# A change to a kernel

A Trainium2 kernel in Tile. Each change is traced through the code before it is run; then its result is given, and at the end why.

## The inputs

From the reference program:

~~~python
D_MODEL = 1024
BATCH = 1
SEQ = 512
DEPTH = 2
GROUP_WIDTH = D_MODEL // 2
FOX_HEAD_DIM = 64
FOX_HEADS = GROUP_WIDTH // FOX_HEAD_DIM
FOX_BLOCK = 128
FOX_F_BIAS_INIT = 3.0
GDN_HEAD_DIM = 128
GDN_HEADS = GROUP_WIDTH // GDN_HEAD_DIM
GDN_CHUNK = 64
SHORT_CONV = 4
HGRN_EXPAND = 128
HGRN_HEAD_DIM = 128
HGRN_HEADS = GROUP_WIDTH // HGRN_HEAD_DIM
HGRN_CHUNK = 64
M2_HEAD_DIM = 64
M2_HEADS = GROUP_WIDTH // M2_HEAD_DIM
M2_GROUPS = 2
M2_STATE = 128
M2_CHUNK = 128
D_FF = 2816
FFN_CONV = 3
NORM_EPS = 1e-6
HGRN_KW = HGRN_HEADS * HGRN_EXPAND
M2_BC = M2_GROUPS * M2_STATE
EVEN_SPLITS = [GROUP_WIDTH, GROUP_WIDTH, GROUP_WIDTH, FOX_HEADS, 3 * GROUP_WIDTH, GDN_HEADS, GDN_HEADS]
EVEN_IN = sum(EVEN_SPLITS) + GROUP_WIDTH
ODD_SPLITS = [HGRN_KW, HGRN_KW, GROUP_WIDTH, GROUP_WIDTH, GROUP_WIDTH, GROUP_WIDTH + 2 * M2_BC]
ODD_IN = sum(ODD_SPLITS) + M2_HEADS
kernel_name = 'fox_gdn_hgrn2_ssd_hybrid'
_first_inputs = setup_inputs
~~~

The reference program's inputs, by name, type and shape:

~~~text
x: float32 [1, 512, 1024]
norm_gains: float32 [2, 4, 1024]
w_out: float32 [2, 1024, 1024]
ffn_w_up: float32 [2, 1024, 5632]
ffn_conv_w: float32 [2, 3, 5632]
ffn_conv_b: float32 [2, 5632]
ffn_w_down: float32 [2, 2816, 1024]
even_w_in: float32 [1024, 3600]
fox_f_bias: float32 [8]
gdn_conv_w: float32 [4, 1536]
gdn_A_log: float32 [4]
gdn_dt_bias: float32 [4]
gdn_norm_gain: float32 [128]
odd_w_in: float32 [1024, 3592]
hgrn_lb_logits: float32 [2, 512]
hgrn_norm_gain: float32 [128]
m2_conv_w: float32 [4, 1024]
m2_conv_b: float32 [1024]
m2_A_log: float32 [8]
m2_dt_bias: float32 [8]
m2_D: float32 [8]
m2_norm_gain: float32 [512]
~~~

## The kernel

This version passes the check below.

~~~python
from contextlib import ExitStack
import numpy as np
import concourse.bass as bass
import concourse.tile as tile
from concourse import mybir
from concourse._compat import with_exitstack
F32 = mybir.dt.float32
F32R = mybir.dt.float32r
U32 = mybir.dt.uint32
AF = mybir.ActivationFunctionType
ALU = mybir.AluOpType
PSUM = bass.MemoryType.PSUM
P = 128
T = 512
NT = T // P
D = 1024
KB = D // P
DFF = 2816
NF = DFF // P
EPS = 1e-6
LEVELS = [64, 32, 16, 8, 4, 2, 1]
C_GCONV, C_MCONV, C_MCB, C_FCONV, C_FCB, C_LBL, C_END = 0, 48, 80, 88, 352, 440, 448
R_FB, R_DTB, R_GAL, R_MDT, R_MAL, R_MD, R_GG, R_HG, R_MG, R_END = 0, 8, 12, 16, 24, 32, 40, 168, 296, 808
K_ID, K_TO, K_SL, K_CM, K_M1, K_LM, K_END = 0, 128, 640, 768, 896, 1024, 1024 + 64 * 7
@with_exitstack
def trunk(ctx: ExitStack, tc: tile.TileContext, x, gains, w_a, w_b, w_o, w_u, w_d, cols, rows, consts, out, taps=None):
    nc = tc.nc
    taps = taps or {}
    NSLOT = 51
    NSIDE = 17
    const = ctx.enter_context(tc.tile_pool(name="const", bufs=1))
    wp = ctx.enter_context(tc.tile_pool(name="wp", bufs=3))
    gp = ctx.enter_context(tc.tile_pool(name="gp", bufs=2))
    sp = ctx.enter_context(tc.tile_pool(name="sp", bufs=NSLOT))
    tiny = ctx.enter_context(tc.tile_pool(name="tiny", bufs=4))
    psA = ctx.enter_context(tc.tile_pool(name="psA", bufs=4, space=PSUM))
    psB = ctx.enter_context(tc.tile_pool(name="psB", bufs=4, space=PSUM))
    seq = [0]
    def nm(s):
        seq[0] += 1
        return f"{s}_{seq[0]}"
    def slot(name, dt=F32):
        return sp.tile([P, T], dt, tag="s", name=nm(name))
    def side(name, dt=F32):
        return sp.tile([P, T], dt, tag="f", name=nm(name), bufs=NSIDE)
    def bankA(name="pa"):
        return psA.tile([P, T], F32, tag="a", name=nm(name))
    def bankB(name="pb"):
        return psB.tile([P, T], F32, tag="b", name=nm(name))
    def tn(n, name="t", tag=None, bufs=None):
        tag = tag or f"n{n}"
        return tiny.tile([P, n], F32, tag=tag, name=nm(name), **({"bufs": bufs} if bufs else {}))
    def keep(n, name):
        return const.tile([P, n], F32, tag=name, name=name)
    V, S, G, PE = nc.vector, nc.scalar, nc.gpsimd, nc.tensor
    def tap(name, t, sl=None):
        if name in taps:
            nc.sync.dma_start(taps[name], t)
    def bc3(col, n, w):
        return col.unsqueeze(2).to_broadcast([P, n, w])
    def bcm(m, n):
        return m.unsqueeze(1).to_broadcast([P, n, m.shape[1]])
    def v4(t):
        return t.rearrange("p (a b) -> p a b", b=P)
    kc = keep(K_END, "kc")
    nc.scalar.dma_start(kc[:, 0:P], consts[:, 0:P])
    col = keep(C_END, "col")
    row = keep(R_END, "row")
    def load_small():
        nc.scalar.dma_start(kc[:, P:], consts[:, P:])
        nc.scalar.dma_start(col, cols)
        nc.scalar.dma_start(row, rows.partition_broadcast(P))
    ident = kc[:, K_ID:K_ID + P]
    triU = kc[:, K_TO:K_TO + P]
    triones = kc[:, K_TO:K_TO + T]
    ones = kc[:, K_TO + P:K_TO + 2 * P]
    sL = kc[:, K_SL:K_SL + P]
    cmask = kc[:, K_CM:K_CM + P]
    m1 = kc[:, K_M1:K_M1 + P]
    lm = {h: kc[:, K_LM + 64 * i:K_LM + 64 * (i + 1)] for i, h in enumerate(LEVELS)}
    negh = keep(32, "negh")
    V.memset(negh, -0.5)
    def rsq(out_, in_, n):
        G.tensor_tensor(out_, in_, negh[:, :n], op=ALU.pow)
    dram = ctx.enter_context(tc.tile_pool(name="dram", bufs=1, space=bass.MemoryType.DRAM))
    xs_dram = dram.tile([T, D], F32, name="xs_dram")
    MS = P * P + P
    dM = dram.tile([16 * MS], F32, name="dM")
    dX = dram.tile([16 * MS], F32, name="dX")
    def chunk4(d, n):
        ap = d[:]
        return bass.AP(ap.tensor, ap.offset + 4 * n * MS, [[P, P], [MS, 4], [1, P]])
    def diag16(d):
        ap = d[:]
        return bass.AP(ap.tensor, ap.offset, [[16 * P + 16, P], [P, 16], [1, 16]])
    def load_gain(layer, which, eng=None):
        g = gp.tile([P, D], F32, tag="g", name=nm("g"))
        (eng or nc.sync).dma_start(g, gains[layer, which].partition_broadcast(P))
        return g
    def wsplit(src):
        raw = wp.tile([P, D], F32, tag="raw", name=nm("raw"))
        nc.sync.dma_start(raw, src)
        hi = wp.tile([P, D], F32R, tag="hi", name=nm("hi"))
        lo = wp.tile([P, D], F32R, tag="lo", name=nm("lo"))
        S.copy(hi, raw)
        V.tensor_tensor(lo, raw, hi.bitcast(F32), op=ALU.subtract)
        return hi, lo
    def split_to(hi, lo, src):
        S.copy(hi, src)
        V.tensor_tensor(lo, src, hi.bitcast(F32), op=ALU.subtract)
    def new_h():
        return [(slot("hh", F32R), slot("hl", F32R)) for _ in range(KB)]
    def prenorm(t, xt, gain, hT, bank=None):
        ss = tn(2, "ss")
        for i in range(2):
            j = slot("junk")
            S.activation(j, xt[i], AF.Square, accum_out=ss[:, i:i + 1])
        ms = tn(1, "ms")
        V.tensor_scalar(ms, ss[:, 0:1], ss[:, 1:2], 1.0 / D, ALU.add, ALU.mult)
        V.tensor_scalar(ms, ms, EPS, None, ALU.add)
        r = tn(1, "r")
        rsq(r, ms, 1)
        for i in range(2):
            xn = slot("xn")
            V.scalar_tensor_tensor(xn, xt[i], r, gain[:, i * T:(i + 1) * T], ALU.mult, ALU.mult)
            pt = (bank or bankB)("pt")
            for b in range(4):
                PE.transpose(pt[:, b * P:(b + 1) * P], xn[:, b * P:(b + 1) * P], ident)
            for b in range(4):
                hi, lo = hT[4 * i + b]
                split_to(hi[:, t * P:(t + 1) * P], lo[:, t * P:(t + 1) * P], pt[:, b * P:(b + 1) * P])
    def postnorm(xt, y, gain):
        ss = tn(2, "ss")
        for i in range(2):
            j = slot("junk")
            S.activation(j, y[i], AF.Square, accum_out=ss[:, i:i + 1])
        tmp = [slot("tmp"), slot("tmp")]
        for i in range(2):
            V.tensor_tensor(tmp[i], y[i], gain[:, i * T:(i + 1) * T], op=ALU.mult)
        ms = tn(1, "ms")
        V.tensor_scalar(ms, ss[:, 0:1], ss[:, 1:2], 1.0 / D, ALU.add, ALU.mult)
        V.tensor_scalar(ms, ms, EPS, None, ALU.add)
        r = tn(1, "r")
        rsq(r, ms, 1)
        for i in range(2):
            V.scalar_tensor_tensor(xt[i], tmp[i], r, xt[i], ALU.mult, ALU.add)
    def fm_mm(ps, w, hT, a, b):
        hi, lo = w
        for k in range(KB):
            hh, hl = hT[k]
            wh, wl = hi[:, k * P:(k + 1) * P], lo[:, k * P:(k + 1) * P]
            PE.matmul(ps[:, a:b], lhsT=wh, rhs=hh[:, a:b], start=(k == 0), stop=False)
            PE.matmul(ps[:, a:b], lhsT=wh, rhs=hl[:, a:b], start=False, stop=False)
            PE.matmul(ps[:, a:b], lhsT=wl, rhs=hh[:, a:b], start=False, stop=(k == KB - 1))
    def fm_blocks(srcs, hT, done, nsplit=0):
        held = []
        for i, src in enumerate(srcs):
            w = wsplit(src)
            ps = bankA("fm")
            if i < nsplit:
                fm_mm(ps, w, hT, 0, 2 * P)
                held.append((i, ps, w))
                if i == nsplit - 1:
                    for j, pj, wj in held:
                        fm_mm(pj, wj, hT, 2 * P, T)
                        done(j, pj)
            else:
                fm_mm(ps, w, hT, 0, T)
                done(i, ps)
    def tm_group(srcs, hT, done):
        banks = [bankA("tm") for _ in range(NT)]
        for i, src in enumerate(srcs):
            hi, lo = wsplit(src)
            for kk in range(2):
                k = 2 * i + kk
                hh, hl = hT[k]
                wh, wl = hi[:, kk * T:(kk + 1) * T], lo[:, kk * T:(kk + 1) * T]
                for t in range(NT):
                    a, b = t * P, (t + 1) * P
                    PE.matmul(banks[t], lhsT=hh[:, a:b], rhs=wh, start=(k == 0), stop=False)
                    PE.matmul(banks[t], lhsT=hh[:, a:b], rhs=wl, start=False, stop=False)
                    PE.matmul(banks[t], lhsT=hl[:, a:b], rhs=wh, start=False, stop=(k == KB - 1))
        for t in range(NT):
            done(t, banks[t])
    def out_group(srcs, lhs, bank, between=None, at=0):
        y = [[bank("y") for _ in range(2)] for _ in range(2)]
        n = len(srcs)
        for k, src in enumerate(srcs):
            if k == at and between is not None:
                between()
            hi, lo = wsplit(src)
            for j, (ah, al) in enumerate(lhs(k)):
                for half in range(2):
                    c = slice(half * T, (half + 1) * T)
                    PE.matmul(y[j][half], lhsT=ah, rhs=hi[:, c], start=(k == 0), stop=False)
                    PE.matmul(y[j][half], lhsT=ah, rhs=lo[:, c], start=False, stop=False)
                    PE.matmul(y[j][half], lhsT=al, rhs=hi[:, c], start=False, stop=(k == n - 1))
        return y
    def conv(ps, taps_, bias, width, slot=slot):
        y = slot("cv")
        S.activation(y, ps, AF.Identity, bias=bias if bias is not None else 0.0, scale=taps_[:, width - 1:width])
        for s_ in range(1, width):
            V.scalar_tensor_tensor(y[:, s_:], ps[:, :T - s_], taps_[:, width - 1 - s_:width - s_], y[:, s_:], ALU.mult, ALU.add)
        return y
    def silu_half(out_, yh, slot=slot):
        th = slot("th")
        S.activation(th, yh, AF.Tanh)
        V.scalar_tensor_tensor(out_, th, 1.0, yh, ALU.add, ALU.mult)
    def softplus(xs, n, tagp):
        na = tn(n, "na", tagp + "a", 1)
        V.scalar_tensor_tensor(na, xs, -1.0, xs, ALU.mult, ALU.min)
        u = tn(n, "u", tagp + "u", 1)
        S.activation(u, na, AF.Exp)
        d = tn(n, "d", tagp + "d", 1)
        V.tensor_scalar(d, u, 2.0, None, ALU.add)
        rd = tn(n, "rd", tagp + "r", 1)
        V.reciprocal(rd, d)
        sd = tn(n, "sd", tagp + "s", 1)
        V.scalar_tensor_tensor(sd, u, 2.0, rd, ALU.mult, ALU.mult)
        s2 = tn(n, "s2", tagp + "2", 1)
        V.scalar_tensor_tensor(s2, sd, 0.25, sd, ALU.mult, ALU.mult)
        q = tn(n, "q", tagp + "q", 1)
        V.tensor_scalar(q, s2, 1.0 / 15, None, ALU.mult)
        for c in (13, 11, 9, 7, 5, 3):
            V.scalar_tensor_tensor(q, q, 1.0 / c, s2, ALU.add, ALU.mult)
        V.scalar_tensor_tensor(q, q, 1.0, sd, ALU.add, ALU.mult)
        spl = tn(n, "spl", tagp + "o", 1)
        V.scalar_tensor_tensor(spl, xs, 0.0, q, ALU.max, ALU.add)
        return spl
    def small_cols(ps, n, slot=slot):
        zr = slot("zr")
        S.copy(zr[:n, :], ps[:n, :])
        pz = bankB("pz")
        for t in range(NT):
            PE.transpose(pz[:, t * n:(t + 1) * n], zr[:n, t * P:(t + 1) * P], ident[:n, :n])
        return pz[:, :NT * n].rearrange("p (t n) -> p t n", n=n)
    def to_mx(src):
        pt = bankB("pt")
        for b in range(4):
            PE.transpose(pt[:, b * P:(b + 1) * P], src[:, b * P:(b + 1) * P], ident)
        hi, lo = slot("mxh", F32R), slot("mxl", F32R)
        split_to(hi, lo, pt)
        return hi, lo
    def mixer0(hT, xload, finish):
        fq = [None] * 4
        fk = [None] * 4
        fv = [None] * NT
        small = {}
        def fox_done(i, ps):
            if i == 8:
                small["z"] = small_cols(ps, 16)
                return
            r = slot("fqk")
            if i % 2:
                S.copy(r, ps)
            else:
                V.tensor_copy(r, ps)
            (fq if i < 4 else fk)[i % 4] = r
        def fv_done(t, ps):
            r = slot("fv")
            if t % 2:
                S.copy(r, ps)
            else:
                V.tensor_copy(r, ps)
            fv[t] = r
        fm_blocks([w_a[i] for i in range(8)] + [w_a[8]], hT, fox_done, nsplit=4)
        tm_group([w_a[9 + i] for i in range(4)], hT, fv_done)
        z = small["z"]
        xs = tn(48, "xs", "c48x", 1)
        xs3 = xs.rearrange("p (t n) -> p t n", n=12)
        V.scalar_tensor_tensor(xs3[:, :, 0:8], z[:, :, 0:8], -1.0, bcm(row[:, R_FB:R_FB + 8], NT), ALU.mult, ALU.subtract)
        V.tensor_tensor(xs3[:, :, 8:12], z[:, :, 8:12], bcm(row[:, R_DTB:R_DTB + 4], NT), op=ALU.add)
        eb = tn(16, "eb", "c16e", 1)
        eb3 = eb.rearrange("p (t n) -> p t n", n=4)
        S.activation(eb3, z[:, :, 12:16], AF.Exp, scale=-1.0)
        V.tensor_scalar(eb, eb, 1.0, None, ALU.add)
        beta = tn(16, "beta", "c16b", 1)
        V.reciprocal(beta, eb)
        spl = softplus(xs, 48, "sp0")
        spl3 = spl.rearrange("p (t n) -> p t n", n=12)
        ea = tn(4, "ea", "c4a", 1)
        S.activation(ea, row[:, R_GAL:R_GAL + 4], AF.Exp)
        g = tn(16, "g", "c16g", 1)
        g3 = g.rearrange("p (t n) -> p t n", n=4)
        V.scalar_tensor_tensor(g3, spl3[:, :, 8:12], -1.0, bcm(ea, NT), ALU.mult, ALU.mult)
        sf = tn(32, "sf", "c32f", 1)
        sf3 = sf.rearrange("p (t n) -> p t n", n=8)
        V.tensor_scalar(sf3, spl3[:, :, 0:8], 8.0, None, ALU.mult)
        pc = bankB("pc")
        for t in range(NT):
            PE.matmul(pc[:8, t * P:T], lhsT=sf[:, t * 8:(t + 1) * 8], rhs=triones[:, :T - t * P], start=(t == 0), stop=(t == NT - 1))
        crh = slot("crh", F32R)
        crl = slot("crl", F32R)
        S.copy(crh[:8], pc[:8])
        V.tensor_tensor(crl[:8], pc[:8], crh[:8].bitcast(F32), op=ALU.subtract)
        sel = [slot("sel", F32R) for _ in range(2)]
        for i in range(2):
            V.tensor_copy(v4(sel[i])[:8], ident[:8, i * 4:i * 4 + 4].unsqueeze(2).to_broadcast([8, 4, P]))
        gch = keep(48, "gch")
        V.tensor_scalar(gch, col[:, C_GCONV:C_GCONV + 48], 0.5, None, ALU.mult)
        gch3 = gch.rearrange("p (b j) -> p b j", j=4)
        qkv = [None] * 12
        sq = {}
        def gdn_done(i, ps):
            y = conv(ps, gch3[:, i, :], None, 4)
            r = slot("qkv")
            silu_half(r, y)
            qkv[i] = r
            if i < 8:
                s2 = slot("sq")
                G.tensor_tensor(s2, r, r, op=ALU.mult)
                sq[i] = s2
        fm_blocks([w_a[13 + i] for i in range(12)], hT, gdn_done)
        qT, kR, vR = qkv[0:4], qkv[4:8], qkv[8:12]
        gg = [None] * NT
        def gate_done(t, ps):
            yh = slot("gh")
            S.activation(yh, ps, AF.Copy, scale=0.5)
            sg = slot("gg")
            silu_half(sg, yh)
            G.tensor_tensor(v4(sg), v4(sg), bcm(row[:, R_GG:R_GG + P], 4), op=ALU.mult)
            gg[t] = sg
        tm_group([w_a[25 + i] for i in range(4)], hT, gate_done)
        pn = bankB("pn")
        for n in range(NT):
            for h in range(4):
                PE.matmul(pn[:, n * 4 + h:n * 4 + h + 1], lhsT=sq[4 + h][:, n * P:(n + 1) * P], rhs=ones[:, 0:1], start=True, stop=True)
                PE.matmul(pn[:, 16 + n * 4 + h:17 + n * 4 + h], lhsT=sq[h][:, n * P:(n + 1) * P], rhs=ones[:, 0:1], start=True, stop=True)
        nn = tn(32, "nn", "c32n", 1)
        V.tensor_scalar(nn, pn[:, 0:32], EPS, None, ALU.add)
        rn = tn(32, "rn", "c32r", 1)
        rsq(rn, nn, 32)
        rk = rn[:, 0:16]
        cq = tn(16, "cq", "c16q", 1)
        V.tensor_scalar(cq, rn[:, 16:32], float(P) ** -0.5, None, ALU.mult)
        cq2 = tn(16, "cq2", "c16q2", 1)
        V.scalar_tensor_tensor(cq2, cq, 1.0 / P, cq, ALU.mult, ALU.mult)
        pg = bankB("pg")
        PE.matmul(pg[:, 0:16], lhsT=triU, rhs=g, start=True, stop=True)
        PE.matmul(pg[:, 16:32], lhsT=ones, rhs=g, start=True, stop=True)
        PE.matmul(pg[:, 32:48], lhsT=sL, rhs=g, start=True, stop=True)
        ec = tn(48, "ec", "c48e", 1)
        S.activation(ec, pg[:, 0:48], AF.Exp)
        eG, eGl, eGd = ec[:, 0:16], ec[:, 16:32], ec[:, 32:48]
        nbg = tn(16, "nbg", "c16n", 1)
        V.scalar_tensor_tensor(nbg, beta, -1.0, eG, ALU.mult, ALU.mult)
        og = [None] * NT
        st = {"S": None}
        def gdn_pre(n):
            cs = slice(n * P, (n + 1) * P)
            ci = slice(n * 4, n * 4 + 4)
            W = slot("W")
            G.tensor_tensor(v4(W), bcm(sL, 4), bc3(g[:, ci], 4, P), op=ALU.mult)
            pd = bankB("pd")
            PE.matmul(pd, lhsT=triU, rhs=W, start=True, stop=True)
            E = slot("E")
            S.activation(E, pd, AF.Exp)
            G.tensor_tensor(v4(E), v4(E), bcm(sL, 4), op=ALU.mult)
            pdt = bankB("pdt")
            for h in range(4):
                PE.matmul(pdt[:, h * P:(h + 1) * P], lhsT=W[:, h * P:(h + 1) * P], rhs=triU, start=True, stop=True)
            ET = slot("ET")
            S.activation(ET, pdt, AF.Exp)
            G.tensor_tensor(v4(ET), v4(ET), bcm(triU, 4), op=ALU.mult)
            pk = bankB("pk")
            for h in range(4):
                PE.transpose(pk[:, h * P:(h + 1) * P], kR[h][:, cs], ident)
            kt = slot("kt")
            V.tensor_tensor(v4(kt), v4(pk), bc3(rk[:, ci], 4, P), op=ALU.mult)
            kd = slot("kd")
            G.tensor_tensor(v4(kd), v4(kt), bc3(eGd[:, ci], 4, P), op=ALU.mult)
            pk2 = bankB("pk2")
            for h in range(4):
                PE.transpose(pk2[:, h * P:(h + 1) * P], kt[:, h * P:(h + 1) * P], ident)
            kT = slot("kT")
            S.copy(kT, pk2)
            pv = bankB("pv")
            for h in range(4):
                PE.transpose(pv[:, h * P:(h + 1) * P], vR[h][:, cs], ident)
            vb = slot("vb")
            V.tensor_tensor(v4(vb), v4(pv), bc3(beta[:, ci], 4, P), op=ALU.mult)
            pm = bankB("pm")
            for h in range(4):
                hs = slice(h * P, (h + 1) * P)
                PE.matmul(pm[:, hs], lhsT=kT[:, hs], rhs=kT[:, hs], start=True, stop=True)
            M = slot("M")
            for h in range(4):
                hs = slice(h * P, (h + 1) * P)
                V.scalar_tensor_tensor(M[:, hs], pm[:, hs], beta[:, n * 4 + h:n * 4 + h + 1], E[:, hs], ALU.mult, ALU.mult)
            pa = bankB("pa")
            for h in range(4):
                hs = slice(h * P, (h + 1) * P)
                PE.matmul(pa[:, hs], lhsT=kT[:, hs], rhs=qT[h][:, cs], start=True, stop=True)
            AT = slot("AT")
            V.tensor_tensor(AT, pa, ET, op=ALU.mult)
            nc.sync.dma_start(chunk4(dM, n), v4(M))
            return dict(kd=kd, kT=kT, vb=vb, AT=AT, M=M)
        def base16():
            Ms = slot("Ms")
            nc.sync.dma_start(Ms[:, 0:256].rearrange("p (i j) -> p i j", j=16), diag16(dM))
            V.memset(Ms[:, 0:256:17], -1.0)
            Xs = slot("Xs")
            V.memset(Xs[:, 0:256], 0.0)
            V.memset(Xs[:, 0:256:17], 1.0)
            M3 = Ms[:, 0:256].rearrange("p (i j) -> p i j", j=16)
            X3 = Xs[:, 0:256].rearrange("p (i j) -> p i j", j=16)
            for i in range(1, 16):
                w = i + 1
                tmp = tn(256, "sub", "c256", 2)
                t3 = tmp[:, :w * w].rearrange("p (a b) -> p a b", b=w)
                V.tensor_tensor(t3, M3[:, i:i + 1, 0:w].to_broadcast([P, w, w]), X3[:, 0:w, 0:w].rearrange("p j c -> p c j"), op=ALU.mult)
                V.tensor_reduce(X3[:, i, 0:w], t3, axis=mybir.AxisListType.X, op=ALU.add, negate=True)
            nc.sync.dma_start(diag16(dX), X3)
        def load_X(n, c):
            X = slot("X")
            nc.sync.dma_start(v4(X), chunk4(dX, n))
            py = bankB("py")
            for h in range(4):
                hs = slice(h * P, (h + 1) * P)
                PE.transpose(py[:, hs], X[:, hs], ident)
            Y = slot("Y")
            S.copy(Y, py)
            c["X"], c["Y"] = X, Y
        def gdn_level(hb, c):
            M, X, Y = c["M"], c["X"], c["Y"]
            nb = 64 // hb
            def half(ap, which):
                return ap.rearrange("p (b two j) -> p b two j", two=2, j=hb)[:, :, which, :]
            pp = bankB("pp")
            for h in range(4):
                hs = slice(h * P, (h + 1) * P)
                PE.matmul(pp[:, h * 64:(h + 1) * 64], lhsT=M[:, hs], rhs=half(Y[:, hs], 1), start=True, stop=True)
            Pm = slot("Pm")
            V.tensor_tensor(Pm[:, 0:256].rearrange("p (h b) -> p h b", h=4), pp[:, 0:256].rearrange("p (h b) -> p h b", h=4), bcm(lm[hb], 4), op=ALU.mult)
            pq = bankB("pq")
            for h in range(4):
                hs = slice(h * P, (h + 1) * P)
                PE.matmul(pq[:, h * 64:(h + 1) * 64], lhsT=X[:, hs], rhs=Pm[:, h * 64:(h + 1) * 64], start=True, stop=True)
            V.tensor_tensor(half(Y, 1), half(Y, 1), pq[:, 0:256].rearrange("p (b j) -> p b j", j=hb), op=ALU.subtract)
            if hb < 64:
                px = bankB("px")
                for h in range(4):
                    hs = slice(h * P, (h + 1) * P)
                    PE.transpose(px[:, hs], Y[:, hs], ident)
                c["X"] = slot("X")
                S.copy(c["X"], px)
        def gdn_scan(n, c):
            cs = slice(n * P, (n + 1) * P)
            S0 = st["S"]
            hsl = [slice(h * P, (h + 1) * P) for h in range(4)]
            if S0 is None:
                r = c["vb"]
            else:
                pks = bankB("pks")
                for h in range(4):
                    PE.matmul(pks[:, hsl[h]], lhsT=c["kT"][:, hsl[h]], rhs=S0[:, hsl[h]], start=True, stop=True)
                r = slot("r")
                for h in range(4):
                    V.scalar_tensor_tensor(r[:, hsl[h]], pks[:, hsl[h]], nbg[:, n * 4 + h:n * 4 + h + 1], c["vb"][:, hsl[h]], ALU.mult, ALU.add)
            pu = bankB("pu")
            for h in range(4):
                PE.matmul(pu[:, hsl[h]], lhsT=c["Y"][:, hsl[h]], rhs=r[:, hsl[h]], start=True, stop=True)
            u = slot("u")
            S.copy(u, pu)
            if n < NT - 1:
                pst = bankB("pst")
                for h in range(4):
                    PE.matmul(pst[:, hsl[h]], lhsT=c["kd"][:, hsl[h]], rhs=u[:, hsl[h]], start=True, stop=True)
                S1 = slot("S")
                if S0 is None:
                    V.tensor_copy(S1, pst)
                else:
                    for h in range(4):
                        V.scalar_tensor_tensor(S1[:, hsl[h]], S0[:, hsl[h]], eGl[:, n * 4 + h:n * 4 + h + 1], pst[:, hsl[h]], ALU.mult, ALU.add)
                st["S"] = S1
            po = bankB("po")
            for h in range(4):
                PE.matmul(po[:, hsl[h]], lhsT=c["AT"][:, hsl[h]], rhs=u[:, hsl[h]], start=True, stop=True)
            o = slot("o")
            if S0 is None:
                S.copy(o, po)
            else:
                pqs = bankB("pqs")
                for h in range(4):
                    PE.matmul(pqs[:, hsl[h]], lhsT=qT[h][:, cs], rhs=S0[:, hsl[h]], start=True, stop=True)
                qs = slot("qs")
                V.tensor_tensor(v4(qs), v4(pqs), bc3(eG[:, n * 4:n * 4 + 4], 4, P), op=ALU.mult)
                V.tensor_tensor(o, po, qs, op=ALU.add)
            ss = tn(4, "gs", "c4s", 2)
            for h in range(4):
                j = slot("junk")
                S.activation(j[:, :P], o[:, hsl[h]], AF.Square, accum_out=ss[:, h:h + 1])
            V.tensor_tensor(ss, ss, cq2[:, n * 4:n * 4 + 4], op=ALU.mult)
            V.tensor_scalar(ss, ss, EPS, None, ALU.add)
            f = tn(4, "gf", "c4f", 2)
            rsq(f, ss, 4)
            V.tensor_tensor(f, f, cq[:, n * 4:n * 4 + 4], op=ALU.mult)
            for h in range(4):
                V.scalar_tensor_tensor(gg[n][:, hsl[h]], o[:, hsl[h]], f[:, h:h + 1], gg[n][:, hsl[h]], ALU.mult, ALU.mult)
            og[n] = gg[n]
        cks = [gdn_pre(n) for n in range(NT)]
        base16()
        for n in range(NT):
            load_X(n, cks[n])
        for hb in (16, 32, 64):
            for n in range(NT):
                gdn_level(hb, cks[n])
        for n in range(NT):
            gdn_scan(n, cks[n])
        of = [side("of") for _ in range(NT)]
        for h in range(8):
            pb = bankA("pb")
            PE.matmul(pb, lhsT=v4(sel[h // 4])[:8, h % 4, :], rhs=crh[:8], start=True, stop=False)
            PE.matmul(pb, lhsT=v4(sel[h // 4])[:8, h % 4, :], rhs=crl[:8], start=False, stop=True)
            cB = side("cB")
            S.copy(cB, pb)
            cM = side("cM")
            G.tensor_tensor(v4(cM), v4(cB), bcm(cmask, 4), op=ALU.add)
            hp = slice((h % 2) * 64, (h % 2) * 64 + 64)
            po = bankA("po")
            rs = tn(4, "rs", "c4r", 2)
            for Q in range(NT):
                qs_ = slice(Q * P, (Q + 1) * P)
                nk = (Q + 1) * P
                ps = bankA("ps")
                PE.matmul(ps[:, :nk], lhsT=fq[h // 2][hp, qs_], rhs=fk[h // 2][hp, :nk], start=True, stop=True)
                s = side("s")
                m0 = tn(1, "m0")
                V.tensor_tensor_reduce(s[:, qs_], ps[:, qs_], cM[:, qs_], 1.0, -3.0e38, ALU.add, ALU.max, accum_out=m0)
                if Q:
                    m = tn(1, "m")
                    V.tensor_tensor_reduce(s[:, :Q * P], ps[:, :Q * P], cB[:, :Q * P], 1.0, m0, ALU.add, ALU.max, accum_out=m)
                else:
                    m = m0
                mn = tn(1, "mn")
                V.tensor_scalar(mn, m, -0.125, None, ALU.mult)
                p = side("p")
                S.activation(p[:, :nk], s[:, :nk], AF.Exp, bias=mn, scale=0.125, accum_out=rs[:, Q:Q + 1])
                pt = bankA("pt")
                for b in range(Q + 1):
                    PE.transpose(pt[:, b * P:(b + 1) * P], p[:, b * P:(b + 1) * P], ident)
                pT = side("pT")
                S.copy(pT[:, :nk], pt[:, :nk])
                for b in range(Q + 1):
                    PE.matmul(po[:, Q * 64:(Q + 1) * 64], lhsT=pT[:, b * P:(b + 1) * P], rhs=fv[b][:, h * 64:(h + 1) * 64], start=(b == 0), stop=(b == Q))
            ri = tn(4, "ri", "c4i", 2)
            V.reciprocal(ri, rs)
            for Q in range(NT):
                V.tensor_scalar(of[Q][:, h * 64:(h + 1) * 64], po[:, Q * 64:(Q + 1) * 64], ri[:, Q:Q + 1], None, ALU.mult)
        return [lambda Q=Q: (of[Q], og[Q]) for Q in range(NT)]
    def mixer1(hT):
        l0, l1 = col[:, C_LBL:C_LBL + 4], col[:, C_LBL + 4:C_LBL + 8]
        mx = tn(4, "lm", "c4l0", 1)
        V.tensor_tensor(mx, l0, l1, op=ALU.max)
        dd = tn(8, "ld", "c8l", 1)
        V.tensor_tensor(dd[:, 0:4], l0, mx, op=ALU.subtract)
        V.tensor_tensor(dd[:, 4:8], l1, mx, op=ALU.subtract)
        S.activation(dd, dd, AF.Exp)
        V.tensor_tensor(mx, dd[:, 0:4], dd[:, 4:8], op=ALU.add)
        rl = tn(4, "lr", "c4l1", 1)
        V.reciprocal(rl, mx)
        oml = tn(4, "oml", "c4l2", 1)
        lb = tn(4, "lb", "c4l3", 1)
        V.tensor_tensor(oml, dd[:, 0:4], rl, op=ALU.mult)
        V.tensor_tensor(lb, dd[:, 4:8], rl, op=ALU.mult)
        rmask = slot("rmask")
        G.memset(rmask, 1.0)
        G.memset(v4(rmask)[:, :, 0:1], 0.0)
        q = [None] * 4
        k = [None] * 4
        f = [None] * 4
        def hg_done(i, ps):
            sg = slot("sg")
            S.activation(sg, ps, AF.Sigmoid)
            if i < 4:
                V.tensor_tensor(sg, sg, ps, op=ALU.mult)
                q[i] = sg
            else:
                h = i - 4
                s2 = slot("k")
                S.activation(s2, ps, AF.Sigmoid, scale=-1.0)
                V.tensor_scalar(sg, sg, oml[:, h:h + 1], lb[:, h:h + 1], ALU.mult, ALU.add)
                V.tensor_scalar(s2, s2, oml[:, h:h + 1], None, ALU.mult)
                f[h] = sg
                k[h] = s2
        fm_blocks([w_b[i] for i in range(8)], hT, hg_done, nsplit=4)
        hv = [None] * NT
        gg = [None] * NT
        def hv_done(t, ps):
            r = slot("hv")
            if t % 2:
                S.copy(r, ps)
            else:
                V.tensor_copy(r, ps)
            hv[t] = r
        def gate_done(t, ps):
            sg = slot("hgg")
            S.activation(sg, ps, AF.Sigmoid)
            V.tensor_tensor(sg, sg, ps, op=ALU.mult)
            G.tensor_tensor(v4(sg), v4(sg), bcm(row[:, R_HG:R_HG + P], 4), op=ALU.mult)
            gg[t] = sg
        tm_group([w_b[8 + i] for i in range(4)], hT, hv_done)
        tm_group([w_b[12 + i] for i in range(4)], hT, gate_done)
        Gc = [None] * 4
        for h in range(4):
            lf = slot("lf")
            S.activation(lf, f[h], AF.Ln)
            Gc[h] = slot("G")
            V.tensor_tensor_scan(Gc[h], rmask, lf, 0.0, ALU.mult, ALU.add)
        pdq = bankB("pdq")
        for h in range(4):
            qk = slot("qk")
            G.tensor_tensor(qk, q[h], k[h], op=ALU.mult)
            for c in range(NT):
                PE.matmul(pdq[:, h * 4 + c:h * 4 + c + 1], lhsT=qk[:, c * P:(c + 1) * P], rhs=ones[:, 0:1], start=True, stop=True)
        dq = tn(16, "dq", "c16dq", 1)
        V.tensor_copy(dq, pdq[:, 0:16])
        acc = [None] * 4
        qg = [None] * 4
        kdt = [None] * 4
        eGh = [None] * 4
        for h in range(4):
            A = slot("acc")
            G.tensor_tensor(v4(A), bcm(ident, 4), bc3(dq[:, h * 4:h * 4 + 4], 4, P), op=ALU.mult)
            acc[h] = A
            for hb in LEVELS:
                nb = 64 // hb
                def half(ap, which):
                    return ap.rearrange("p (b two j) -> p b two j", two=2, j=hb)[:, :, which, :]
                Z = slot("Z")
                if hb > 1:
                    g4 = Gc[h].rearrange("p (b two j) -> p b two j", two=2, j=hb)
                    ref = g4[:, :, 0, hb - 1:hb].to_broadcast([P, 4 * nb, hb])
                    V.tensor_tensor(half(Z, 0), ref, g4[:, :, 0, :], op=ALU.subtract)
                    G.tensor_tensor(half(Z, 1), g4[:, :, 1, :], ref, op=ALU.subtract)
                    S.activation(Z, Z, AF.Exp)
                    V.tensor_tensor(half(Z, 0), half(Z, 0), half(k[h], 0), op=ALU.mult)
                    G.tensor_tensor(half(Z, 1), half(Z, 1), half(q[h], 1), op=ALU.mult)
                    L = Z
                else:
                    G.tensor_tensor(half(Z, 1), half(f[h], 1), half(q[h], 1), op=ALU.mult)
                    L = k[h]
                pz = bankB("pz")
                for c in range(NT):
                    cs = slice(c * P, (c + 1) * P)
                    PE.matmul(pz[:, c * 64:(c + 1) * 64], lhsT=L[:, cs], rhs=half(Z[:, cs], 1), start=True, stop=True)
                for c in range(NT):
                    V.copy_predicated(half(A[:, c * P:(c + 1) * P], 1), lm[hb].bitcast(U32).rearrange("p (b j) -> p b j", j=hb),
                                      pz[:, c * 64:(c + 1) * 64].rearrange("p (b j) -> p b j", j=hb))
            eg = slot("eg")
            S.activation(eg, Gc[h], AF.Exp)
            el = tn(4, "el", f"c4el{h}", 1)
            G.tensor_copy(el, v4(eg)[:, :, P - 1])
            eGh[h] = el
            qq = slot("qg")
            G.tensor_tensor(qq, q[h], eg, op=ALU.mult)
            qg[h] = qq
            kd = slot("kd")
            V.tensor_tensor(v4(kd), v4(Gc[h])[:, :, P - 1:P].to_broadcast([P, 4, P]), v4(Gc[h]), op=ALU.subtract)
            S.activation(kd, kd, AF.Exp)
            G.tensor_tensor(kd, kd, k[h], op=ALU.mult)
            pk = bankB("pk")
            for c in range(NT):
                PE.transpose(pk[:, c * P:(c + 1) * P], kd[:, c * P:(c + 1) * P], ident)
            kt = slot("kt")
            S.copy(kt, pk)
            kdt[h] = kt
        oh = [None] * NT
        st = {"S": None}
        def hgrn_scan(c):
            cs = slice(c * P, (c + 1) * P)
            hsl = [slice(h * P, (h + 1) * P) for h in range(4)]
            S0 = st["S"]
            po = bankB("po")
            for h in range(4):
                PE.matmul(po[:, hsl[h]], lhsT=acc[h][:, cs], rhs=hv[c][:, hsl[h]], start=True, stop=(S0 is None))
                if S0 is not None:
                    PE.matmul(po[:, hsl[h]], lhsT=qg[h][:, cs], rhs=S0[:, hsl[h]], start=False, stop=True)
            if c < NT - 1:
                pst = bankB("pst")
                for h in range(4):
                    PE.matmul(pst[:, hsl[h]], lhsT=kdt[h][:, cs], rhs=hv[c][:, hsl[h]], start=True, stop=True)
                S1 = slot("S")
                if S0 is None:
                    V.tensor_copy(S1, pst)
                else:
                    for h in range(4):
                        V.scalar_tensor_tensor(S1[:, hsl[h]], S0[:, hsl[h]], eGh[h][:, c:c + 1], pst[:, hsl[h]], ALU.mult, ALU.add)
                st["S"] = S1
            ss = tn(4, "hs", "c4s", 2)
            for h in range(4):
                j = slot("junk")
                S.activation(j[:, :P], po[:, hsl[h]], AF.Square, accum_out=ss[:, h:h + 1])
            V.tensor_scalar(ss, ss, 1.0 / P, EPS, ALU.mult, ALU.add)
            ff = tn(4, "hf", "c4f", 2)
            rsq(ff, ss, 4)
            for h in range(4):
                V.scalar_tensor_tensor(gg[c][:, hsl[h]], po[:, hsl[h]], ff[:, h:h + 1], gg[c][:, hsl[h]], ALU.mult, ALU.mult)
            oh[c] = gg[c]
        mh = keep(40, "mh")
        V.tensor_scalar(mh, col[:, C_MCONV:C_MCONV + 40], 0.5, None, ALU.mult)
        mh3 = mh[:, 0:32].rearrange("p (b j) -> p b j", j=4)
        mb = mh[:, 32:40]
        xbc = [None] * 8
        small = {}
        def ssd_done(i, ps):
            if i < 8:
                y = conv(ps, mh3[:, i, :], mb[:, i:i + 1], 4, side)
                r = side("xbc")
                silu_half(r, y, side)
                xbc[i] = r
            else:
                small["z"] = small_cols(ps, 8, side)
        sz = [None] * NT
        def mz_done(t, ps):
            yh = side("zh")
            S.activation(yh, ps, AF.Copy, scale=0.5)
            r = side("sz")
            silu_half(r, yh, side)
            sz[t] = r
        fm_blocks([w_b[16 + i] for i in range(9)], hT, ssd_done)
        tm_group([w_b[25 + i] for i in range(4)], hT, mz_done)
        z = small["z"]
        xs = tn(32, "xs1", "c32x", 1)
        V.tensor_tensor(xs.rearrange("p (t n) -> p t n", n=8), z, bcm(row[:, R_MDT:R_MDT + 8], NT), op=ALU.add)
        dt = softplus(xs, 32, "sp1")
        ea = tn(8, "ea1", "c8a", 1)
        S.activation(ea, row[:, R_MAL:R_MAL + 8], AF.Exp)
        a = tn(32, "a", "c32a", 1)
        V.scalar_tensor_tensor(a.rearrange("p (t n) -> p t n", n=8), dt.rearrange("p (t n) -> p t n", n=8), -1.0, bcm(ea, NT), ALU.mult, ALU.mult)
        pg = bankB("pg")
        PE.matmul(pg[:, 0:32], lhsT=triU, rhs=a, start=True, stop=True)
        PE.matmul(pg[:, 32:64], lhsT=ones, rhs=a, start=True, stop=True)
        PE.matmul(pg[:, 64:96], lhsT=sL, rhs=a, start=True, stop=True)
        ec = tn(96, "ec1", "c96", 1)
        S.activation(ec, pg[:, 0:96], AF.Exp)
        eA, eAl, eAd = ec[:, 0:32], ec[:, 32:64], ec[:, 64:96]
        prev = {"S": None}
        def v8(t):
            return t.rearrange("p (h d) -> p h d", d=64)
        def ssd(c):
            cs = slice(c * P, (c + 1) * P)
            ci = slice(c * 8, c * 8 + 8)
            px = bankB("px")
            for b in range(4):
                PE.transpose(px[:, b * P:(b + 1) * P], xbc[b][:, cs], ident)
            X = side("X")
            V.tensor_tensor(v8(X), v8(px), bc3(dt[:, ci], 8, 64), op=ALU.mult)
            xd = side("xd")
            V.tensor_tensor(v8(xd), v8(px), bc3(row[:, R_MD:R_MD + 8], 8, 64), op=ALU.mult)
            pcb = bankB("pcb")
            for g_ in range(2):
                PE.matmul(pcb[:, g_ * P:(g_ + 1) * P], lhsT=xbc[4 + g_][:, cs], rhs=xbc[6 + g_][:, cs], start=True, stop=True)
            cbm = side("cbm")
            V.tensor_tensor(v4(cbm)[:, 0:2], v4(pcb)[:, 0:2], bcm(triU, 2), op=ALU.mult)
            py = bankB("py")
            for g_ in range(2):
                W = side("W")
                G.tensor_tensor(v4(W), bcm(sL, 4), bc3(a[:, c * 8 + g_ * 4:c * 8 + g_ * 4 + 4], 4, P), op=ALU.mult)
                pd = bankB("pd")
                for h in range(4):
                    PE.matmul(pd[:, h * P:(h + 1) * P], lhsT=W[:, h * P:(h + 1) * P], rhs=triU, start=True, stop=True)
                LT = side("LT")
                S.activation(LT, pd, AF.Exp)
                G.tensor_tensor(v4(LT), v4(LT), bcm(cbm[:, g_ * P:(g_ + 1) * P], 4), op=ALU.mult)
                for h in range(4):
                    hh = g_ * 4 + h
                    PE.matmul(py[:, hh * 64:(hh + 1) * 64], lhsT=LT[:, h * P:(h + 1) * P], rhs=X[:, hh * 64:(hh + 1) * 64], start=True, stop=True)
            S0 = prev["S"]
            y = side("y")
            if S0 is not None:
                pf = bankB("pf")
                for g_ in range(2):
                    PE.matmul(pf[:, g_ * 256:(g_ + 1) * 256], lhsT=xbc[6 + g_][:, cs], rhs=S0[:, g_ * 256:(g_ + 1) * 256], start=True, stop=True)
                V.tensor_tensor(v8(y), v8(pf), bc3(eA[:, ci], 8, 64), op=ALU.mult)
                G.tensor_tensor(xd, xd, y, op=ALU.add)
            V.tensor_tensor(y, py, xd, op=ALU.add)
            if c < NT - 1:
                pb = bankB("pb")
                for g_ in range(2):
                    PE.transpose(pb[:, g_ * P:(g_ + 1) * P], xbc[4 + g_][:, cs], ident)
                bt = side("bt")
                S.copy(bt[:, 0:256], pb[:, 0:256])
                Xd = side("Xd")
                G.tensor_tensor(v8(Xd), v8(X), bc3(eAd[:, ci], 8, 64), op=ALU.mult)
                pst = bankB("pst")
                for g_ in range(2):
                    PE.matmul(pst[:, g_ * 256:(g_ + 1) * 256], lhsT=bt[:, g_ * P:(g_ + 1) * P], rhs=Xd[:, g_ * 256:(g_ + 1) * 256], start=True, stop=True)
                S1 = side("pS")
                if S0 is None:
                    V.tensor_copy(S1, pst)
                else:
                    G.tensor_tensor(v8(S1), v8(S0), bc3(eAl[:, ci], 8, 64), op=ALU.mult)
                    V.tensor_tensor(S1, S1, pst, op=ALU.add)
                prev["S"] = S1
            G.tensor_tensor(y, y, sz[c], op=ALU.mult)
            ss = tn(2, "ys", "c2s", 2)
            for g_ in range(2):
                j = side("junk")
                S.activation(j[:, :256], y[:, g_ * 256:(g_ + 1) * 256], AF.Square, accum_out=ss[:, g_:g_ + 1])
            V.tensor_scalar(ss, ss, 1.0 / 256, EPS, ALU.mult, ALU.add)
            ff = tn(2, "yf", "c2f", 2)
            rsq(ff, ss, 2)
            om = side("om")
            for g_ in range(2):
                gs = slice(g_ * 256, (g_ + 1) * 256)
                V.scalar_tensor_tensor(om[:, gs], y[:, gs], ff[:, g_:g_ + 1], row[:, R_MG + g_ * 256:R_MG + (g_ + 1) * 256], ALU.mult, ALU.mult)
            return om
        def part(c):
            hgrn_scan(c)
            return oh[c], ssd(c)
        return [lambda c=c: part(c) for c in range(NT)]
    xt = [None] * NT
    hT = new_h()
    g0 = load_gain(0, 0, nc.scalar)
    def load_x(src, t):
        r = [slot("x"), slot("x")]
        for i in range(2):
            nc.sync.dma_start(r[i], src[t * P:(t + 1) * P, i * T:(i + 1) * T])
        return r
    for t in range(NT):
        prenorm(t, load_x(x, t), g0, hT)
    load_small()
    zero = slot("zero")
    G.memset(zero, 0.0)
    dXf = dX.rearrange("(p f) -> p f", p=P)
    for a_ in range(0, MS // 8, T):
        w_ = min(T, MS // 8 - a_)
        nc.scalar.dma_start(dXf[:, a_:a_ + w_], zero[:, :w_])
    for layer in range(2):
        parts = mixer0(hT, None, None) if layer == 0 else mixer1(hT)
        gpost = load_gain(layer, 1)
        gpre = load_gain(layer, 2)
        hT = new_h()
        norms = None
        for grp in range(2):
            mxs = []
            for j in range(2):
                c = grp * 2 + j
                o1, o2 = parts[c]()
                tap(f"o1_{layer}_{c}", o1)
                tap(f"o2_{layer}_{c}", o2)
                mxs.append((to_mx(o1), to_mx(o2)))
            def lhs(k):
                return [(m[k // 4][0][:, (k % 4) * P:(k % 4 + 1) * P], m[k // 4][1][:, (k % 4) * P:(k % 4 + 1) * P]) for m in mxs]
            y = out_group([w_o[layer, k] for k in range(KB)], lhs, bankA if grp == 0 else bankB, norms, 2)
            def norms(y=y, grp=grp):
                for j in range(2):
                    t = grp * 2 + j
                    xt[t] = load_x(x if layer == 0 else xs_dram, t)
                    postnorm(xt[t], y[j], gpost)
                    for i in range(2):
                        tap(f"x1_{layer}_{t}_{i}", xt[t][i])
                    prenorm(t, xt[t], gpre, hT, bankA if grp == 0 else bankB)
        norms()
        act = [None] * NF
        hold = {}
        fcw = col[:, C_FCONV + layer * 132:C_FCONV + (layer + 1) * 132].rearrange("p (b j) -> p b j", j=3)
        fcb = col[:, C_FCB + layer * 44:C_FCB + (layer + 1) * 44]
        order = []
        for j in range(NF):
            order += [j, NF + j]
        def up_done(i, ps):
            b = order[i]
            y = conv(ps, fcw[:, b, :], fcb[:, b:b + 1], 3)
            if b < NF:
                S.activation(y, y, AF.Silu)
                hold[b] = y
            else:
                sg = hold.pop(b - NF)
                V.tensor_tensor(y, y, sg, op=ALU.mult)
                act[b - NF] = y
        fm_blocks([w_u[layer, b] for b in order], hT, up_done, nsplit=4)
        gpost = load_gain(layer, 3)
        if layer == 0:
            gpre = load_gain(1, 0)
            hT = new_h()
        norms = None
        for grp in range(2):
            def lhs(k):
                hl = slot("ahl", F32R)
                hi, lo = hl[:, 0:256], hl[:, 256:512]
                split_to(hi, lo, act[k][:, grp * 256:(grp + 1) * 256])
                return [(hi[:, j * P:(j + 1) * P], lo[:, j * P:(j + 1) * P]) for j in range(2)]
            y = out_group([w_d[layer, k] for k in range(NF)], lhs, bankA if grp == 0 else bankB, norms, 3)
            def norms(y=y, grp=grp):
                for j in range(2):
                    t = grp * 2 + j
                    postnorm(xt[t], y[j], gpost)
                    if layer == 0:
                        for i in range(2):
                            tap(f"x2_{t}_{i}", xt[t][i])
                            nc.sync.dma_start(xs_dram[t * P:(t + 1) * P, i * T:(i + 1) * T], xt[t][i])
                        prenorm(t, xt[t], gpre, hT, bankA if grp == 0 else bankB)
                    else:
                        for i in range(2):
                            nc.sync.dma_start(out[t * P:(t + 1) * P, i * T:(i + 1) * T], xt[t][i])
        norms()
def _blocks(w):
    k, n = w.shape
    return np.ascontiguousarray(w.reshape(KB, P, n // P, P).transpose(2, 1, 0, 3).reshape(n // P, P, KB * P))
def _wide(w):
    return np.ascontiguousarray(w.reshape(4, 2, P, T).transpose(0, 2, 1, 3).reshape(4, P, 2 * T))
def _padded(ws):
    n = sum(w.shape[1] for w in ws)
    return np.concatenate(list(ws) + [np.zeros((D, P - n), np.float32)], axis=1)
def _shape_consts():
    i = np.arange(P)
    ident = np.eye(P, dtype=np.float32)
    tri = (i[:, None] <= i[None, :]).astype(np.float32)
    sl = (i[:, None] > i[None, :]).astype(np.float32)
    cm = np.where(i[:, None] >= i[None, :], 0.0, -1.0e30).astype(np.float32)
    m1 = ((i[:, None] % 2 == 1) & (i[None, :] == i[:, None] - 1)).astype(np.float32)
    parts = [ident, tri, np.ones((P, T - P), np.float32), sl, cm, m1]
    for h in LEVELS:
        t = i[(i // h) % 2 == 1]
        parts.append((((i[:, None] // h) % 2 == 0) & (i[:, None] // (2 * h) == t[None, :] // (2 * h))).astype(np.float32))
    return np.ascontiguousarray(np.concatenate(parts, axis=1))
def layout(I):
    I = {k: np.asarray(v) for k, v in I.items()}
    e = I["even_w_in"]
    w_a = np.concatenate([
        _blocks(e[:, 0:1024]),
        _blocks(_padded([e[:, 1536:1544], e[:, 3080:3088]])),
        _wide(e[:, 1024:1536]),
        _blocks(e[:, 1544:3080]),
        _wide(e[:, 3088:3600]),
    ])
    o = I["odd_w_in"]
    w_b = np.concatenate([
        _blocks(o[:, 0:1024]),
        _wide(o[:, 1024:1536]),
        _wide(o[:, 1536:2048]),
        _blocks(o[:, 2560:3584]),
        _blocks(_padded([o[:, 3584:3592]])),
        _wide(o[:, 2048:2560]),
    ])
    w_u = np.stack([_blocks(I["ffn_w_up"][l]) for l in range(2)])
    def percol(w):
        j, n = w.shape
        return w.reshape(j, n // P, P).transpose(2, 1, 0).reshape(P, -1)
    fc, fb = I["ffn_conv_w"], I["ffn_conv_b"]
    cols = np.concatenate(
        [percol(I["gdn_conv_w"]), percol(I["m2_conv_w"]), percol(I["m2_conv_b"][None]), percol(fc[0]), percol(fc[1]),
         percol(fb[0][None]), percol(fb[1][None]), percol(I["hgrn_lb_logits"][0][None]), percol(I["hgrn_lb_logits"][1][None])], axis=1)
    rows = np.concatenate([I["fox_f_bias"], I["gdn_dt_bias"], I["gdn_A_log"], I["m2_dt_bias"], I["m2_A_log"], I["m2_D"],
                           I["gdn_norm_gain"], I["hgrn_norm_gain"], I["m2_norm_gain"]])
    arrs = dict(x=I["x"].reshape(T, D), gains=I["norm_gains"], w_a=w_a, w_b=w_b, w_o=I["w_out"].reshape(2, KB, P, D), w_u=w_u,
                w_d=I["ffn_w_down"].reshape(2, NF, P, D), cols=cols, rows=rows, consts=_shape_consts())
    return {k: np.ascontiguousarray(v) for k, v in arrs.items()}
def kernel(**inputs):
    import concourse.bacc as bacc
    from concourse.bass_utils import run_bass_kernel_spmd
    nc = bacc.Bacc("TRN2", target_bir_lowering=False, num_devices=1)
    arrays, args = {}, []
    for name, a in layout(inputs).items():
        arrays[f"in_{name}"] = a
        args.append(nc.dram_tensor(f"in_{name}", a.shape, mybir.dt.from_np(a.dtype), kind="ExternalInput").ap())
    args.append(nc.dram_tensor("out_0", (T, D), F32, kind="ExternalOutput").ap())
    with tile.TileContext(nc) as tc:
        trunk(tc, *args)
    r = run_bass_kernel_spmd(nc, [arrays], core_ids=[0])
    return r.results[0]["out_0"].reshape(1, T, D)
~~~

## The check

Each version is built for the chip and then run in the instruction-level simulator with its race detector on. The run must end, and the outputs must be finite and agree with the reference within bounds. A version can fail by a data race, a semaphore race, a deadlock, NaN or inf, wrong values, a read of memory that it has not written, or a refusal by the build. The simulator fills memory that was never written with NaN and refuses most reads of bytes that still belong to an earlier tile. Tile gives a tile its slot at its first write; tiles of one tag take their slots in the order in which the code first writes them, while other ready work may be reordered; a deadlock over slots is found when the kernel is built.

## Change 1, to the kernel above

~~~diff
--- before.py
+++ after.py
@@ -238,7 +238,7 @@
         pt = bankB("pt")
         for b in range(4):
             PE.transpose(pt[:, b * P:(b + 1) * P], src[:, b * P:(b + 1) * P], ident)
-        hi, lo = slot("mxh", F32R), slot("mxl", F32R)
+        hi, lo = side("mxh", F32R), side("mxl", F32R)
         split_to(hi, lo, pt)
         return hi, lo
     def mixer0(hT, xload, finish):
@@ -843,7 +843,7 @@
                 mxs.append((to_mx(o1), to_mx(o2)))
             def lhs(k):
                 return [(m[k // 4][0][:, (k % 4) * P:(k % 4 + 1) * P], m[k // 4][1][:, (k % 4) * P:(k % 4 + 1) * P]) for m in mxs]
-            y = out_group([w_o[layer, k] for k in range(KB)], lhs, bankA if grp == 0 else bankB, norms, 2)
+            y = out_group([w_o[layer, k] for k in range(KB)], lhs, bankA if grp == 0 else bankB, norms, 1)
             def norms(y=y, grp=grp):
                 for j in range(2):
                     t = grp * 2 + j
@@ -878,11 +878,11 @@
         norms = None
         for grp in range(2):
             def lhs(k):
-                hl = slot("ahl", F32R)
+                hl = side("ahl", F32R)
                 hi, lo = hl[:, 0:256], hl[:, 256:512]
                 split_to(hi, lo, act[k][:, grp * 256:(grp + 1) * 256])
                 return [(hi[:, j * P:(j + 1) * P], lo[:, j * P:(j + 1) * P]) for j in range(2)]
-            y = out_group([w_d[layer, k] for k in range(NF)], lhs, bankA if grp == 0 else bankB, norms, 3)
+            y = out_group([w_d[layer, k] for k in range(NF)], lhs, bankA if grp == 0 else bankB, norms, 2)
             def norms(y=y, grp=grp):
                 for j in range(2):
                     t = grp * 2 + j
~~~

### Trace

1. The diff, in order.
 - `to_mx`: `mxh` and `mxl` go from tag "s" of `sp` (51 slots) to tag "f" (`NSIDE = 17`). Same [128, 512] F32R shape.
 - Attention `out_group`: `at` goes from 2 to 1, which moves `norms` of group 0 ahead of weight k=1 in group 1.
 - FFN `lhs`: `ahl` goes from tag "s" to tag "f".
 - FFN `out_group`: `at` goes from 3 to 2.

2. Legality. `side(name, dt=F32)` takes the dtype, and F32R and F32 are both 4 bytes, so the "f" slot keeps its 2 KiB per partition. `split_to` writes all of `hi` and `lo` before any matmul reads them. No pool grows. This closes for space, dtype and unwritten bytes.

3. Does tag "f" hold enough in layer 0? `mixer0` writes, per head, `cB`, `cM`, `s`, `p`, `pT`, and then its columns of `of` (4 tiles). The parts are lambdas that return finished tiles, so no head work remains to be written when `to_mx` begins. Group 0 needs 4 `of` + 8 `mx` = 12 of 17. Group 1 writes 8 more: 2 `of` remain, and the first 8 `mx` are released by group 0's matmuls, which depend on nothing from group 1. This fits.

4. Layer 1, state before the parts. `ssd_done` leaves `xbc[0..7]` in "f": 8 tiles. `mz_done` leaves `sz[0..3]`: 4 tiles. The conv outputs, `th`, `zh` and `zr` are dead by then. Every `xbc` tile is read again in `ssd(3)` (`px`, `pcb`, and `pf` for 6 and 7), so 8 stay held throughout. Base: 12.

5. `ssd(0)` by hand. `X`, `xd`, `cbm`, `W`, `LT`: 12 + 5 = 17, exactly full. The second `W` follows the `pd` matmuls that free the first, and the second `LT` likewise follows the `py` matmuls. Then `y`, `bt`, `Xd`, `S1` fit as `xd`, `cbm` and `X` go. At the end `sz[0]` is consumed by `G.tensor_tensor(y, y, sz[c], op=ALU.mult)`. Held: 8 `xbc` + 3 `sz` + `S1` + `om` = 13.

6. The new tiles. `mxs.append((to_mx(o1), to_mx(o2)))` runs inside the `j` loop, before part 1. `to_mx(o1)` takes 2 (15). `to_mx(o2)` takes 2 (17), and its transposes release `om` (16). Held: 8 + 3 + 1 + 4 = 16.

7. `ssd(1)` by hand. `X = side("X")` takes slot 17. `xd = side("xd")` needs an eighteenth. Can any holder let go first?
 - `xbc`: last reads in `ssd(3)`.
 - `sz[1]`: read after `y`, which is first written after `xd`. `sz[2]` and `sz[3]` are read later still.
 - `S1` (`prev["S"]`): its last read is the update of the new `S1`, also written after `xd`.
 - `X`: read by the `py` matmuls with `LT`, whose first write follows `xd`.
 None of these goes.

8. Can the `mx` tiles of part 0 go early, since ready work may be reordered? Their readers are the j=0 matmuls of `out_group`, k=0..3 for `o1` and k=4..7 for `o2`. The j=0 matmuls need only weights and bankA banks, so k=0, 1, 2 could run ahead. For k=3, `wsplit` needs a fourth `hi` and `lo` from `wp`, which has `bufs=3`. The `hi` of k=0 is released only after `y[1][half]` matmuls with `mxs[1]`, which come from `to_mx(o1)` and `to_mx(o2)` of part 1. The `mxs[1]` tiles are side tiles first written after `xd`. So the k=3 matmuls cannot run, neither pair of part 0 is released, and the cycle is closed: `xd` waits on `mx`, `mx` on k=3, k=3 on part 1, part 1 on `xd`.

9. Does `hgrn_scan(1)` free anything in "f"? Of the tags of `sp` it uses "s" only. It cannot help.

10. The remaining hunks. `norms` at k=1 or k=2 reads `y` banks of the previous group, finished by then; group 0 has `norms = None`. Group 1 draws its `y` from bankB while `norms` uses bankA, so the reorder asks for no bank twice. `ahl` needs only one tile per k, released by its own matmuls, with `xbc` and `sz` dead by that time. These close.

11. Weighing. The only fault found is the shortage in step 7: demand of 18 against 17 with no release possible, on every schedule that keeps first writes in tag order. It is met as a slot cycle when the kernel is built, ahead of any numerical result. The forecast is a deadlock.

Verdict before the run: it deadlocks (chance of passing: 4 in 100).

### Result

The version deadlocked.

~~~text
DeadlockException: Deadlock detected!
Tile g_2240_10954 (needed by I-10955, InstDMACopy from kernel.py::98) is waiting for a slot of tag 'g' of pool 'gp' (bufs=2); all of that tag's slots are held by g_1726_8242, g_1727_8244.
Tile hi_1835_8565 (needed by I-8567, InstTensorCopy from kernel.py::105) is waiting for a slot of tag 'hi' of pool 'wp' (bufs=3); all of that tag's slots are held by hi_1826_8511, hi_1829_8529, hi_1832_8547.
Tile raw_1843_8617 (needed by I-8618, InstDMACopy from kernel.py::102) is waiting for a slot of tag 'raw' of pool 'wp' (bufs=3); all of that tag's slots are held by raw_1834_8563, raw_1837_8581, raw_1840_8599.
Tile xd_1793_8419 (needed by I-8420, InstTensorTensor from kernel.py::750) is waiting for a slot of tag 'f' of pool 'sp' (bufs=17); all of that tag's slots are held by X_1792_8417, mxh_1777_8364, mxh_1780_8373, mxl_1778_8365, mxl_1781_8374, pS_1770_8345, sz_1705_8191, sz_1708_8197, sz_1711_8203, xbc_1628_7737, xbc_1635_7777, xbc_1642_7817, xbc_1649_7857, xbc_1656_7897, xbc_1663_7937, xbc_1670_7977, xbc_1677_8017.
If the tiles on a line above must be live at the same time, raise bufs= for their tag or give some of them another tag.
  line 960, in kernel: with tile.TileContext(nc) as tc:
~~~

## Trying a fix

Steps 7 and 8 found it. The message's fourth line is `xd_1793` waiting on tag 'f' (bufs=17), held by 8 `xbc`, 3 `sz`, `pS`, 4 `mxh`/`mxl` and `X`. Adding `cbm` and one of `W` or `LT` needs 20 slots, partly taken from tag "s".

~~~diff
--- before.py
+++ after.py
@@ -27,6 +27,6 @@
     nc = tc.nc
     taps = taps or {}
-    NSLOT = 51
-    NSIDE = 17
+    NSLOT = 50
+    NSIDE = 20
     const = ctx.enter_context(tc.tile_pool(name="const", bufs=1))
     wp = ctx.enter_context(tc.tile_pool(name="wp", bufs=3))
~~~

Part 1 starts with 16 side tiles and peaks at 20, because `W` dies before `LT` is written and `cbm` goes before `y`; after both `to_mx` calls 19 stay. Two net slots add 4 KiB to roughly 199 KiB per partition, under 208. The risk is tag "s" at 50: the projection phase of `mixer0` counts 49, while `load_X` relies, as before, on fox heads releasing their inputs. Chance of passing: 86 in 100.

The patched version passed the check.

The run confirms that 20 slots in tag "f" and 50 in tag "s" suffice for a build and a passing check; the patched version was not run on a chip. It does not prove 20 or 49 to be least counts. The patch cures the fault for the check and keeps every hunk of the change. It gives up one slot of "s" and 4 KiB; leaving `NSLOT` at 51 would keep that slot at 2 KiB more, but it was not run.

## Why change 1 failed

The rule that decides is that tiles of one tag get their slots in the order of their first writes, so a tile whose last reader needs, directly or through another tag's slots, a tile first written after `xd` cannot make room for it. It is the stated rule of the check, and the limit comes from `NSIDE = 17`. In the kernel before the change the `to_mx` tiles used tag "s", outside those 17.

On a chip. The build stops while the instructions are being ordered, so no program exists and nothing reaches a chip.

The trace in hindsight. The forecast was right, and the cause too. Step 7 decided it, and step 8 closed the way out through the three `hi` slots; the message confirms both. Step 3 holds too: every tile that the message names belongs to layer 1, so layer 0 did fit in 17 slots. Step 5 counts `W` and `LT` together, but `LT` is first written after the `pd` matmuls, which are the last readers of `W`, so `ssd(0)` needs 16 slots and not 17; the verdict does not rest on that. Step 10 holds in the simulator: the patched version keeps `at` at 1 and 2, `ahl` on `side`, and `to_mx` on `side` in both layers. These hunks ran together, so none was tested alone.

To carry over. When a tile moves to another shared tag, count, at each first write of that tag, all holders whose last reader comes later, including tiles kept across the next call of a lambda. Then check whether a reader could run early or is itself held up by another pool, as by `wp` here.
